# A change to a kernel

A Trainium2 kernel in Tile for eight cores. Each change is traced through the code before it is run; then its result is given, and at the end why.

## The reference

~~~python
import jax, jax.numpy as jnp
from jax import lax
import numpy as np
D_MODEL = 1024
BATCH = 1
SEQ = 512
DEPTH = 1
CHUNK = 64
LEFT_CHUNKS = 8
HEAD_DIM = 64
N_HEADS_A = 8
N_HEADS_B = 8
WIDTH_A = N_HEADS_A * HEAD_DIM
WIDTH_B = N_HEADS_B * HEAD_DIM
MAX_REL = 128
N_REL = 2 * MAX_REL + 1
QUERY_BLOCK = 128
D_FF = 2816
CONV_WIDTH = 3
IN_WIDTH = 3 * WIDTH_A + 3 * WIDTH_B + 2 * D_MODEL
EPS = 1e-6
kernel_name = "hybrid_chunked_stickbreaking_convglu_block"
def rms_norm(x, gain):
    xf = x.astype(jnp.float32)
    y = xf * lax.rsqrt(jnp.mean(xf * xf, axis=-1, keepdims=True) + EPS)
    return (y * gain.astype(jnp.float32)).astype(x.dtype)
def chunked_attention(q, k, v, q_gain, k_gain, rel_bias):
    b, s, h, dh = q.shape
    nc = s // CHUNK
    band = (LEFT_CHUNKS + 1) * CHUNK
    q = rms_norm(q, q_gain)
    k = rms_norm(k, k_gain)
    qc = q.reshape(b, nc, CHUNK, h, dh)
    pad = ((0, 0), (LEFT_CHUNKS * CHUNK, 0), (0, 0), (0, 0))
    kp = jnp.pad(k, pad).reshape(b, nc + LEFT_CHUNKS, CHUNK, h, dh)
    vp = jnp.pad(v, pad).reshape(b, nc + LEFT_CHUNKS, CHUNK, h, dh)
    kb = jnp.concatenate([kp[:, i:i + nc] for i in range(LEFT_CHUNKS + 1)], axis=2)
    vb = jnp.concatenate([vp[:, i:i + nc] for i in range(LEFT_CHUNKS + 1)], axis=2)
    scores = jnp.einsum('bnqhd,bnkhd->bnhqk', qc, kb).astype(jnp.float32) * (dh ** -0.5)
    r = jnp.arange(CHUNK)[:, None]
    key_off = jnp.arange(band)[None, :] - LEFT_CHUNKS * CHUNK
    rel = r - key_off
    idx = jnp.clip(rel, -MAX_REL, MAX_REL) + MAX_REL
    bias = rel_bias[:, idx].astype(jnp.float32)
    valid = (jnp.arange(nc)[:, None] * CHUNK + key_off) >= 0
    scores = jnp.where(valid[None, :, None, None, :], scores + bias[None, None], -jnp.inf)
    probs = jax.nn.softmax(scores, axis=-1).astype(v.dtype)
    out = jnp.einsum('bnhqk,bnkhd->bnqhd', probs, vb)
    return out.reshape(b, s, h * dh)
def stick_breaking_attention(q, k, v):
    b, s, h, dh = q.shape
    nb = s // QUERY_BLOCK
    kh = k.transpose(0, 2, 1, 3)
    vh = v.transpose(0, 2, 1, 3)
    qblocks = q.transpose(0, 2, 1, 3).reshape(b, h, nb, QUERY_BLOCK, dh).transpose(2, 0, 1, 3, 4)
    key_pos = jnp.arange(s)
    def block(args):
        qb, blk = args
        z = jnp.einsum('bhqd,bhkd->bhqk', qb, kh).astype(jnp.float32) * (dh ** -0.5)
        q_pos = blk * QUERY_BLOCK + jnp.arange(QUERY_BLOCK)
        causal = key_pos[None, :] < q_pos[:, None]
        log_keep = jnp.where(causal, -jax.nn.softplus(z), 0.0)
        log_after = lax.cumsum(log_keep, axis=3, reverse=True) - log_keep
        w = jnp.where(causal, jnp.exp(jax.nn.log_sigmoid(z) + log_after), 0.0)
        return jnp.einsum('bhqk,bhkd->bhqd', w.astype(vh.dtype), vh)
    out = lax.map(block, (qblocks, jnp.arange(nb)))
    return out.transpose(1, 0, 3, 2, 4).reshape(b, s, h * dh)
def conv_glu(x, w_up, conv_w, conv_b, w_down):
    hid = x @ w_up
    hid = lax.conv_general_dilated(
        hid, conv_w[:, None, :], window_strides=(1,),
        padding=((CONV_WIDTH - 1, 0),),
        dimension_numbers=('NWC', 'WIO', 'NWC'),
        feature_group_count=2 * D_FF) + conv_b
    gate, up = hid[..., :D_FF], hid[..., D_FF:]
    return (jax.nn.silu(gate) * up) @ w_down
def setup_float32(seed: int = 0) -> dict:
    key = jax.random.key(0)
    ks = jax.random.split(key, 16)
    f32 = jnp.float32
    nrm = lambda k, shape, scale: jax.random.normal(k, shape, f32) * scale
    return {
        "x": nrm(ks[0], (BATCH, SEQ, D_MODEL), 1.0),
        "norm1_g": 1.0 + nrm(ks[1], (DEPTH, D_MODEL), 0.02),
        "w_in": nrm(ks[2], (DEPTH, D_MODEL, IN_WIDTH), D_MODEL ** -0.5),
        "q_norm_g": 1.0 + nrm(ks[3], (DEPTH, HEAD_DIM), 0.02),
        "k_norm_g": 1.0 + nrm(ks[4], (DEPTH, HEAD_DIM), 0.02),
        "rel_bias": nrm(ks[5], (DEPTH, N_HEADS_A, N_REL), 0.2),
        "w_branch_a": nrm(ks[6], (DEPTH, WIDTH_A, D_MODEL), WIDTH_A ** -0.5),
        "w_branch_b": nrm(ks[7], (DEPTH, WIDTH_B, D_MODEL), WIDTH_B ** -0.5),
        "w_out": nrm(ks[8], (DEPTH, D_MODEL, D_MODEL), D_MODEL ** -0.5),
        "norm2_g": 1.0 + nrm(ks[9], (DEPTH, D_MODEL), 0.02),
        "w_ffn_up": nrm(ks[10], (DEPTH, D_MODEL, 2 * D_FF), D_MODEL ** -0.5),
        "ffn_conv_w": nrm(ks[11], (DEPTH, CONV_WIDTH, 2 * D_FF), CONV_WIDTH ** -0.5),
        "ffn_conv_b": nrm(ks[12], (DEPTH, 2 * D_FF), 0.01),
        "w_ffn_down": nrm(ks[13], (DEPTH, D_FF, D_MODEL), D_FF ** -0.5),
    }
def reference_float32(x, norm1_g, w_in, q_norm_g, k_norm_g, rel_bias, w_branch_a, w_branch_b,
              w_out, norm2_g, w_ffn_up, ffn_conv_w, ffn_conv_b, w_ffn_down):
    b, s, _ = x.shape
    o1 = 3 * WIDTH_A
    o2 = o1 + 3 * WIDTH_B
    for l in range(DEPTH):
        hn = rms_norm(x, norm1_g[l])
        proj = hn @ w_in[l]
        qa, ka, va = [proj[..., i * WIDTH_A:(i + 1) * WIDTH_A].reshape(b, s, N_HEADS_A, HEAD_DIM)
                      for i in range(3)]
        qb, kb, vb = [proj[..., o1 + i * WIDTH_B:o1 + (i + 1) * WIDTH_B].reshape(b, s, N_HEADS_B, HEAD_DIM)
                      for i in range(3)]
        gate_a = proj[..., o2:o2 + D_MODEL]
        gate_b = proj[..., o2 + D_MODEL:o2 + 2 * D_MODEL]
        out_a = chunked_attention(qa, ka, va, q_norm_g[l], k_norm_g[l], rel_bias[l])
        out_b = stick_breaking_attention(qb, kb, vb)
        mixed = (jax.nn.sigmoid(gate_a) * (out_a @ w_branch_a[l])
                 + jax.nn.sigmoid(gate_b) * (out_b @ w_branch_b[l]))
        x = x + mixed @ w_out[l]
        x = x + conv_glu(rms_norm(x, norm2_g[l]), w_ffn_up[l], ffn_conv_w[l],
                         ffn_conv_b[l], w_ffn_down[l])
    return x
_drawn_inputs = setup_float32
def setup_float32(seed=0):
    import zlib
    import numpy as np
    out = dict(_drawn_inputs(seed))
    spreads = {}
    factors = {'norm1_g': 5.496,
     'q_norm_g': 8.0,
     'k_norm_g': 8.0,
     'rel_bias': 4.946,
     'norm2_g': 3.915,
     'ffn_conv_b': 8.0}
    for name, (base, spread) in spreads.items():
        noise = np.random.default_rng([zlib.crc32(name.encode()), seed]).standard_normal(out[name].shape)
        drawn = base * np.exp(spread * noise) if base else spread * noise
        out[name] = __import__('jax').numpy.asarray(drawn.astype(out[name].dtype))
    for name, factor in factors.items():
        out[name] = (out[name] * factor).astype(out[name].dtype)
    return out
def setup_inputs():
    return {k: jnp.asarray(v).astype(jnp.bfloat16) for k, v in setup_float32(0).items()}
def reference(**inputs):
    out = reference_float32(**{k: v.astype(jnp.float32) for k, v in inputs.items()})
    return jax.tree.map(lambda v: v.astype(jnp.bfloat16), out)
~~~

## The kernel

This version passes the check below.

~~~python
from concourse import mybir
import concourse.bass as bass
ACT = mybir.ActivationFunctionType
V = mybir.AluOpType
BF = mybir.dt.bfloat16
F32 = mybir.dt.float32
F32R = mybir.dt.float32r
I32 = mybir.dt.int32
AXX = mybir.AxisListType.X
G8 = [list(range(8))]
KO = (0, 4, 1, 5, 2, 6, 3, 7)
NEG = -30000.0
EPS = 1e-6
FT = (128, 128, 96)
def input_shard_spec():
    return {}
def kernel(tc, ins, outs):
    E = mybir.EngineType
    with (
        tc.sbuf_pool(name="sb", bufs=1) as sb,
        tc.psum_pool(name="pa", bufs=4) as pa_,
        tc.psum_pool(name="pc", bufs=2) as pc_,
        tc.psum_pool(name="pg", bufs=1) as pg_,
        tc.psum_pool(name="pp", bufs=1) as pp_,
        tc.tile_pool(name="dr", bufs=1, space=bass.MemoryType.DRAM) as dr,
        tc.manual_schedule(engines={E.PE, E.Activation, E.DVE, E.SP}),
    ):
        body(tc, ins, outs, sb, {"a": pa_, "c": pc_, "g": pg_, "p": pp_}, dr)
def body(tc, ins, outs, sb, pools, dr):
    nc = tc.nc
    def ps(tag, shape, dt=F32):
        return pools[tag].tile(shape, dt, name="ps" + tag, tag="ps" + tag)
    def rsqrt_steps(v, y, a):
        nc.vector.tensor_scalar(out=y.bitcast(I32), in0=v.bitcast(I32), scalar1=-0.5,
                                scalar2=float(0x5F1FFFF9), op0=V.mult, op1=V.add)
        nc.vector.scalar_tensor_tensor(out=a, in0=y, scalar=0.81433713, in1=y, op0=V.mult, op1=V.mult)
        nc.vector.tensor_tensor(out=a, in0=a, in1=v, op=V.mult)
        nc.vector.scalar_tensor_tensor(out=a, in0=a, scalar=-2.16239176, in1=a, op0=V.add, op1=V.mult)
        nc.vector.scalar_tensor_tensor(out=y, in0=a, scalar=2.10235001, in1=y, op0=V.add, op1=V.mult)
    def copy(out, in_, **kw):
        nc.scalar.activation(out=out, in_=in_, func=ACT.Copy, **kw)
    x = [sb.tile([128, 1024], BF, name=f"x{t}", tag=f"x{t}") for t in range(4)]
    for t in range(4):
        nc.sync.dma_start(out=x[t][:], in_=ins["x"][0, 128 * t:128 * t + 128, :])
    st1 = sb.tile([8, 128], BF, name="st1")
    nc.scalar.dma_start(out=st1[:], in_=ins["norm1_g"][0].rearrange("(k p) -> k p", p=128))
    pid = nc.sync.partition_id()
    wsrc = ins["w_in"][0].rearrange("(t p) (j hf) -> p t j hf", p=128, hf=512)
    wq = [sb.tile([128, 6, 64], BF, name=f"wq{k}") for k in range(8)]
    for k in KO:
        nc.sync.dma_start(out=wq[k][:], in_=wsrc[:, k, 0:6, bass.ds(pid * 64, 64)])
    rbd = dr.tile([1, 512], BF, name="rbd")
    nc.sync.dma_start(out=rbd[:, 0:257], in_=ins["rel_bias"][0, bass.ds(pid, 1), :])
    nc.sync.dma_start(out=rbd[:, 257:512].unsqueeze(2),
                      in_=ins["rel_bias"][0, bass.ds(pid, 1), 256:257].unsqueeze(1).to_broadcast([1, 255, 1]))
    wg = sb.tile([128, 8, 256], BF, name="wg", tag="wg")
    gsrc = ins["w_in"][0, :, bass.ds(3072 + pid * 256, 256)].rearrange("(t p) f -> p t f", p=128)
    for c in range(2):
        nc.sync.dma_start(out=wg[:, 4 * c:4 * c + 4, :], in_=gsrc[:, 4 * c:4 * c + 4, :])
    st2 = sb.tile([10, 128], BF, name="st2")
    nc.gpsimd.memset(st2[:], 0.0)
    nc.sync.dma_start(out=st2[8:9, 0:64], in_=ins["q_norm_g"][0:1, :])
    nc.sync.dma_start(out=st2[9:10, 0:64], in_=ins["k_norm_g"][0:1, :])
    nc.sync.dma_start(out=st2[0:8, :], in_=ins["norm2_g"][0].rearrange("(k p) -> k p", p=128))
    xo = sb.tile([64, 1024], BF, name="xo")
    nc.sync.dma_start(out=xo[:], in_=ins["x"][0, bass.ds(pid * 64, 64), :])
    hk = sb.tile([128, 384], BF, name="hk")
    rap = rbd[:]
    nc.sync.dma_start(out=hk[:], in_=bass.AP(rap.tensor, rap.offset + 1, [[1, 128], [1, 384]]))
    wab = sb.tile([128, 8, 1024], BF, name="wab")
    for c in range(2):
        nc.sync.dma_start(out=wab[0:64, 4 * c:4 * c + 4, :],
                          in_=ins["w_branch_a"][0, 256 * c:256 * c + 256, :].rearrange("(h f) d -> f h d", f=64))
        nc.sync.dma_start(out=wab[64:128, 4 * c:4 * c + 4, :],
                          in_=ins["w_branch_b"][0, 256 * c:256 * c + 256, :].rearrange("(h f) d -> f h d", f=64))
    cw = sb.tile([8, 352], BF, name="cw")
    for hf in range(2):
        nc.sync.dma_start(out=cw[4 * hf:4 * hf + 3, :], in_=ins["ffn_conv_w"][0, :, bass.ds(pid * 352 + 2816 * hf, 352)])
        nc.sync.dma_start(out=cw[4 * hf + 3:4 * hf + 4, :], in_=ins["ffn_conv_b"][0:1, bass.ds(pid * 352 + 2816 * hf, 352)])
    wo = sb.tile([128, 8, 1024], BF, name="wo")
    for c in range(4):
        nc.sync.dma_start(out=wo[:, 2 * c:2 * c + 2, :],
                          in_=ins["w_out"][0, 256 * c:256 * c + 256, :].rearrange("(k p) d -> p k d", p=128))
    wu = [sb.tile([128, 2, 736], BF, name=f"wu{c}") for c in range(4)]
    for c in range(4):
        nc.gpsimd.memset(wu[c][:, :, 704:736], 0.0)
        for hf in range(2):
            nc.sync.dma_start(
                out=wu[c][:, :, 352 * hf:352 * hf + 352],
                in_=ins["w_ffn_up"][0, 256 * c:256 * c + 256, bass.ds(pid * 352 + 2816 * hf, 352)].rearrange(
                    "(k p) f -> p k f", p=128))
    zb = sb.tile([128, 512], BF, name="zb")
    nc.vector.memset(zb[:], 0.0)
    def warm(n, tag):
        junk = ps(tag, [128, 512])
        for _ in range(n):
            nc.tensor.matmul(junk[:], zb[:, 0:128], zb[:], start=True, stop=True)
    idf = sb.tile([128, 128], F32, name="idf")
    nc.gpsimd.memset(idf[:], 0.0)
    nc.gpsimd.affine_select(out=idf[:], in_=idf[:], compare_op=V.not_equal, fill=1.0, base=0,
                            pattern=[[-1, 128]], channel_multiplier=1)
    idb = sb.tile([128, 128], BF, name="idb")
    nc.vector.tensor_copy(out=idb[:], in_=idf[:])
    trif = sb.tile([128, 128], F32, name="trif")
    nc.gpsimd.memset(trif[:], -1.0)
    nc.gpsimd.affine_select(out=trif[:], in_=trif[:], compare_op=V.is_ge, fill=0.0, base=0,
                            pattern=[[-1, 128]], channel_multiplier=1)
    onef = sb.tile([128, 128], F32, name="onef")
    nc.gpsimd.memset(onef[:], 1.0)
    jb = sb.tile([128, 128], BF, name="jb")
    nc.gpsimd.memset(jb[:], 0.0)
    nc.gpsimd.affine_select(out=jb[:], in_=jb[:], compare_op=V.not_equal, fill=1.0, base=-127,
                            pattern=[[1, 128]], channel_multiplier=1)
    mkb = sb.tile([128, 128], BF, name="mkb")
    nc.gpsimd.memset(mkb[:], 0.0)
    nc.gpsimd.affine_select(out=mkb[:], in_=mkb[:], compare_op=V.is_gt, fill=NEG, base=0,
                            pattern=[[1, 128]], channel_multiplier=-1)
    epst = sb.tile([128, 1], F32, name="epst")
    nc.gpsimd.memset(epst[:], EPS)
    oneb = sb.tile([128, 64], BF, name="oneb")
    nc.gpsimd.memset(oneb[:], 1.0)
    warm(6, "p")
    spw = sb.tile([1, 1], F32, name="spw")
    nc.scalar.activation(out=spw[:], in_=zb[0:1, 0:1], func=ACT.Softplus)
    ssx = sb.tile([128, 4], F32, name="ssx")
    sqj = [sb.tile([128, 1024], BF, name=f"sqj{i}") for i in range(2)]
    xT = [sb.tile([128, 512], F32R, name=f"xT{k}", tag=f"xT{k}") for k in range(8)]
    g1 = sb.tile([128, 8], F32, name="g1")
    pts = [ps(tag, [128, 4, 256], BF) for tag in ("c", "c", "g", "p")]
    def xtr(t):
        for k in range(8):
            nc.tensor.transpose(pts[2 * (t // 2) + k // 4][:, k % 4, 128 * (t % 2):128 * (t % 2) + 128],
                                x[t][:, 128 * k:128 * k + 128], idb[:])
    def xev(h):
        s = slice(256 * h, 256 * h + 256)
        for k in range(8):
            src = pts[2 * h + k // 4][:, k % 4, :]
            if k < 4:
                nc.vector.tensor_scalar(out=xT[k][:, s], in0=src, scalar1=g1[:, k:k + 1], scalar2=None, op0=V.mult)
            else:
                copy(xT[k][:, s], src, scale=g1[:, k:k + 1])
    def xsq(t):
        nc.scalar.activation(out=sqj[0][:], in_=x[t][:], func=ACT.Square, accum_out=ssx[:, t:t + 1])
    pcc = ps("a", [128, 8], BF)
    nc.tensor.transpose(pcc[:], st1[:], idb[0:8, 0:8])
    nc.vector.tensor_copy(out=g1[:], in_=pcc[:])
    xsq(0)
    xtr(0)
    xtr(1)
    tri = sb.tile([128, 128], F32R, name="tri")
    nc.vector.tensor_copy(out=tri[:], in_=trif[:])
    neg1 = sb.tile([128, 128], F32R, name="neg1")
    nc.vector.tensor_scalar(out=neg1[:], in0=onef[:], scalar1=-1.0, scalar2=None, op0=V.mult)
    xev(0)
    xtr(2)
    xtr(3)
    xev(1)
    xsq(1)
    xsq(2)
    nc.vector.tensor_tensor_reduce(out=sqj[1][:], in0=x[3][:], in1=x[3][:], op0=V.mult, op1=V.add, scale=1.0,
                                   scalar=0.0, accum_out=ssx[:, 3:4])
    wqf = [sb.tile([128, 3, 2, 64], F32R, name=f"wqf{k}") for k in range(8)]
    for i, k in enumerate(KO):
        eng = nc.vector if i in (5, 7) else nc.gpsimd
        eng.tensor_copy(out=wqf[k][:].rearrange("p j a f -> p a j f"),
                        in_=wq[k][:].rearrange("p (a j) f -> p a j f", a=2))
    msx = sb.tile([128, 4], F32, name="msx")
    rstd = sb.tile([128, 4], F32, name="rstd")
    rstdt = sb.tile([128, 4], F32, name="rstdt")
    emx = sb.tile([128, 4], F32, name="emx")
    nc.vector.tensor_scalar(out=msx[:], in0=ssx[:], scalar1=1.0 / 1024, scalar2=EPS, op0=V.mult, op1=V.add)
    rsqrt_steps(msx[:], rstd[:], rstdt[:])
    nc.vector.tensor_scalar(out=emx[:], in0=msx[:], scalar1=EPS, scalar2=None, op0=V.mult)
    acc = [ps("a", [128, 3, 2, 64]) for t in range(4)]
    def proj(t, k):
        nc.tensor.matmul(acc[t][:].rearrange("p j a f -> p (j a f)"), xT[k][:, 128 * t:128 * t + 128],
                         wqf[k][:].rearrange("p j a f -> p (j a f)"), start=k == KO[0], stop=k == KO[7])
    for k in KO[:6]:
        for t in range(4):
            proj(t, k)
    def proj_tail(t):
        for k in KO[6:]:
            proj(t, k)
    qkb = [sb.tile([128, 2, 64], F32, name=f"qkb{t}") for t in range(4)]
    qka = [sb.tile([128, 2, 64], F32, name=f"qka{t}") for t in range(4)]
    qks = [sb.tile([128, 2, 64], F32, name=f"qks{t}") for t in range(4)]
    vv = [sb.tile([128, 2, 64], BF, name=f"vv{t}") for t in range(4)]
    ssq = sb.tile([128, 4, 2], F32, name="ssq")
    jnk = [sb.tile([128, 64], F32, name=f"jnk{t}") for t in range(8)]
    qT = sb.tile([128, 512], F32R, name="qT")
    kT = sb.tile([128, 512], F32R, name="kT")
    pq = ps("c", [128, 512])
    pk = ps("c", [128, 512])
    def ssq_k(t):
        nc.vector.tensor_tensor_reduce(out=jnk[t][:], in0=qka[t][:, 1, :], in1=qka[t][:, 1, :], op0=V.mult,
                                       op1=V.add, scale=1.0, scalar=0.0, accum_out=ssq[:, t, 1:2])
    def vcopy(t):
        copy(vv[t][:], acc[t][:, 2], scale=rstd[:, t:t + 1])
    def btr(t):
        nc.tensor.transpose(pq[64:128, 128 * t:128 * t + 128], qkb[t][:, 0, :], idf[:])
        nc.tensor.transpose(pk[64:128, 128 * t:128 * t + 128], qkb[t][:, 1, :], idf[:])
    for t in range(4):
        proj_tail(t)
        nc.vector.tensor_scalar(out=qkb[t][:], in0=acc[t][:, 0:2, 1, :], scalar1=rstd[:, t:t + 1], scalar2=None,
                                op0=V.mult)
        copy(qka[t][:], acc[t][:, 0:2, 0, :])
        nc.scalar.activation(out=jnk[4 + t][:], in_=acc[t][:, 0, 0, :], func=ACT.Square, accum_out=ssq[:, t, 0:1])
        if t == 2:
            btr(0)
    for t in range(1, 4):
        btr(t)
    pc2 = ps("g", [128, 10], BF)
    nc.tensor.transpose(pc2[:], st2[:], idb[0:10, 0:10])
    c2 = sb.tile([128, 10], F32, name="c2")
    kg = sb.tile([64, 1], F32, name="kg")
    ssq_k(0)
    ssq_k(1)
    ssq_k(2)
    ssq_k(3)
    copy(qT[64:128, :], pq[64:128, :])
    copy(kT[64:128, :], pk[64:128, :], scale=0.125)
    nc.vector.tensor_copy(out=c2[:], in_=pc2[:])
    val = sb.tile([128, 8], F32, name="val")
    rsa = sb.tile([128, 8], F32, name="rsa")
    rsat = sb.tile([128, 8], F32, name="rsat")
    nc.vector.scalar_tensor_tensor(out=val[:].rearrange("p (t j) -> p t j", j=2), in0=ssq[:], scalar=1.0 / 64,
                                   in1=emx[:].unsqueeze(2).to_broadcast([128, 4, 2]), op0=V.mult, op1=V.add)
    one = sb.tile([128, 128], F32R, name="one")
    nc.gpsimd.tensor_copy(out=one[:], in_=onef[:])
    onem = sb.tile([128, 128], BF, name="onem")
    nc.gpsimd.memset(onem[:], 1.0 / 1024)
    wgf = sb.tile([128, 8, 256], F32R, name="wgf", tag="wgf")
    dg = sb.tile([128, 4, 128], F32R, name="dg")
    nc.gpsimd.tensor_copy(out=wgf[:, 0:2, :], in_=wg[:, 0:2, :])
    for t in range(4):
        nc.gpsimd.tensor_scalar(out=dg[:, t, :], in0=idf[:], scalar1=rstd[:, t:t + 1], scalar2=None, op0=V.mult)
    for k in range(2, 8, 2):
        nc.gpsimd.tensor_copy(out=wgf[:, k:k + 2, :], in_=wg[:, k:k + 2, :])
    gt = sb.tile([128, 2, 512], BF, name="gt")
    gsc = sb.tile([128, 2, 512], F32, name="gsc", tag="gsc")
    pgs = []
    def gate_mm(c, k0, k1):
        if k0 == 0:
            pgs.append(zt[0] if c else ps("g", [128, 512]))
        for k in range(k0, k1):
            nc.tensor.matmul(pgs[c][:], wgf[:, k, 128 * c:128 * c + 128], xT[k][:], start=k == 0, stop=k == 7)
    def gate_tanh(c):
        nc.scalar.activation(out=gt[:, c, :], in_=gsc[:, c, :], func=ACT.Tanh, scale=0.5)
    pb = ps("p", [128, 512])
    for c, h0 in enumerate((256, 256, 128, 0)):
        nc.tensor.matmul(pb[:, 128 * c:128 * c + 128], hk[:, h0:h0 + 128], jb[:], start=True, stop=True)
    zt = []
    gate_mm(0, 0, 1)
    spt = [sb.tile([128, 512], F32R, name=f"spt{kt}", tag=f"spt{kt}") for kt in range(4)]
    for t in range(4):
        vcopy(t)
    for kt in range(4):
        n = 512 - 128 * kt
        z = ps("a", [128, 512])
        zt.append(z)
        nc.tensor.matmul(z[:, 0:n], kT[64:128, 128 * kt:128 * kt + 128], qT[64:128, 128 * kt:512],
                         start=True, stop=False, skip_group_check=True)
        nc.tensor.matmul(z[:, 0:128], idb[:], mkb[:], start=False, stop=True, skip_group_check=True)
        nc.scalar.activation(out=spt[kt][:, 0:n], in_=z[:, 0:n], func=ACT.Softplus)
    exw = sb.tile([1, 1], F32, name="exw")
    nc.scalar.activation(out=exw[:], in_=spt[3][0:1, 0:1].bitcast(F32), func=ACT.Exp, scale=-1.0)
    rsqrt_steps(val[:], rsa[:], rsat[:])
    nc.vector.scalar_tensor_tensor(out=kg[:], in0=c2[0:64, 8:9], scalar=-0.125, in1=c2[0:64, 9:10],
                                   op0=V.mult, op1=V.mult)
    for t in range(4):
        nc.vector.tensor_tensor(out=qks[t][:], in0=qka[t][:],
                                in1=rsa[:, 2 * t:2 * t + 2].unsqueeze(2).to_broadcast([128, 2, 64]), op=V.mult)
    bm = sb.tile([128, 512], F32, name="bm")
    nc.vector.tensor_scalar(out=bm[:], in0=pb[:], scalar1=-1.0, scalar2=None, op0=V.mult)
    nc.gpsimd.memset(bm[0:64, 448:512], -NEG)
    def cums(jt):
        m = 512 - 128 * jt
        for kt in range(jt + 1):
            n = 512 - 128 * kt
            nc.tensor.matmul(zt[kt][:, n - m:n], (tri if jt == kt else neg1)[:], spt[jt][:, 0:m],
                             start=False, stop=True, skip_group_check=True)
    cums(0)
    for t in range(4):
        nc.tensor.transpose(pk[0:64, 128 * t:128 * t + 128], qks[t][:, 1, :], idf[:])
        nc.tensor.transpose(pq[0:64, 128 * t:128 * t + 128], qks[t][:, 0, :], idf[:])
    cums(1)
    cums(2)
    cums(3)
    rbc = sb.tile([128, 512], F32, name="rbc")
    prb = ps("p", [128, 512])
    nc.tensor.matmul(prb[:], one[:], dg[:].rearrange("p t f -> p (t f)"), start=True, stop=True)
    wT = [sb.tile([128, 512], BF, name=f"wT{kt}", tag=f"wT{kt}") for kt in range(4)]
    def bexp(kt):
        n = 512 - 128 * kt
        nc.scalar.activation(out=wT[kt][:, 0:n], in_=zt[kt][:, 0:n], func=ACT.Exp)
    nc.vector.tensor_scalar(out=kT[0:64, :], in0=pk[0:64, :], scalar1=kg[:, 0:1], scalar2=None, op0=V.mult)
    nc.vector.tensor_copy(out=qT[0:64, 256:512], in_=pq[0:64, 256:512])
    nc.vector.tensor_copy(out=qT[0:64, 0:256], in_=pq[0:64, 0:256])
    for kt in range(4):
        bexp(kt)
    nc.vector.tensor_copy(out=rbc[:], in_=prb[:])
    gate_mm(0, 1, 4)
    ptile = sb.tile([128, 4, 512], BF, name="ptile")
    nmx = sb.tile([128, 4], F32, name="nmx")
    sme = sb.tile([128, 4], F32, name="sme")
    rsm = sb.tile([128, 4], F32, name="rsm")
    pT = [sb.tile([128, qt + 1, 128], BF, name=f"pT{qt}") for qt in range(4)]
    sc = {}
    def scores(qt):
        n = 128 * (qt + 1)
        s = sc[qt] = ps("c", [128, 512]) if qt > 1 else zt[2 - qt]
        nc.tensor.matmul(s[:, 0:n], qT[0:64, 128 * qt:128 * qt + 128], kT[0:64, 0:n], start=True, stop=True)
    sa = [sb.tile([128, 512], F32, name=f"sa{qt}", tag=f"spt{qt}") for qt in range(4)]
    def amax(qt):
        n = 128 * (qt + 1)
        nc.vector.tensor_tensor_reduce(out=sa[qt][:, 0:n], in0=bm[:, 512 - n:512], in1=sc[qt][:, 0:n], op0=V.add,
                                       op1=V.min, scale=1.0, scalar=3.0e38, accum_out=nmx[:, qt:qt + 1])
    def aexp(qt):
        n = 128 * (qt + 1)
        nc.scalar.activation(out=ptile[:, qt, 0:n], in_=sa[qt][:, 0:n], func=ACT.Exp, bias=nmx[:, qt:qt + 1],
                             scale=-1.0, accum_out=sme[:, qt:qt + 1])
    def anorm(qt):
        n = 128 * (qt + 1)
        nc.vector.reciprocal(out=rsm[:, qt:qt + 1], in_=sme[:, qt:qt + 1])
        nc.vector.tensor_scalar(out=ptile[:, qt, 0:n], in0=ptile[:, qt, 0:n], scalar1=rsm[:, qt:qt + 1],
                                scalar2=None, op0=V.mult)
    ppt = {}
    def ptr(qt):
        for kt in range(qt + 1):
            nc.tensor.transpose(ppt[qt][:, kt, :], ptile[:, qt, 128 * kt:128 * kt + 128], idb[:])
    def pcopy(qt):
        nc.vector.tensor_copy(out=pT[qt][:], in_=ppt[qt][:])
    oab = sb.tile([128, 512], BF, name="oab")
    scores(3)
    scores(2)
    scores(1)
    scores(0)
    amax(3)
    aexp(3)
    amax(2)
    aexp(2)
    amax(1)
    aexp(1)
    amax(0)
    aexp(0)
    gate_mm(0, 4, 8)
    pob = zt[3]
    for kt in range(4):
        nc.tensor.matmul(pob[64:128, 128 * kt:512], vv[kt][:, 1, :], wT[kt][:, 0:512 - 128 * kt],
                         start=kt == 0, stop=kt == 3, skip_group_check=True)
    copy(oab[64:128, :], pob[64:128, :])
    ppt[3] = ps("c", [128, 4, 128], BF)
    ppt[2] = ps("c", [128, 3, 128], BF)
    ppt10 = ps("c", [128, 3, 128], BF)
    ppt[1] = ppt10[:, 0:2]
    ppt[0] = ppt10[:, 2:3]
    anorm(3)
    gate_mm(1, 0, 2)
    ptr(3)
    anorm(2)
    gate_mm(1, 2, 4)
    ptr(2)
    pcopy(3)
    anorm(1)
    anorm(0)
    gate_mm(1, 4, 6)
    ptr(1)
    pcopy(2)
    ptr(0)
    pcopy(1)
    pcopy(0)
    gate_mm(1, 6, 8)
    poa = zt[2]
    for qt in (3, 2, 1, 0):
        for kt in range(qt + 1):
            nc.tensor.matmul(poa[0:64, 128 * qt:128 * qt + 128], vv[kt][:, 0, :],
                             pT[qt][:, kt, :], start=kt == 0, stop=kt == qt)
    copy(oab[0:64, :], poa[0:64, :])
    nc.vector.tensor_tensor(out=gsc[:, 0, :], in0=pgs[0][:], in1=rbc[:], op=V.mult)
    gate_tanh(0)
    nc.vector.tensor_tensor(out=gsc[:, 1, :], in0=pgs[1][:], in1=rbc[:], op=V.mult)
    gate_tanh(1)
    oar = sb.tile([128, 8, 64], BF, name="oar")
    with tc.collective(replica_groups=G8, shared_outs=[oar[:]], sems=1, stream="e1") as cc:
        (r,) = cc.sems
        i = cc.remote_dma_broadcast_einops(oar[:], oab[:], remote_sem=r, rearrange="R p (S f) -> S p R f")
        cc.wait_inc(r, i, acquire=[oar[:]])
    gtr = sb.tile([128, 8, 2, 64], BF, name="gtr")
    with tc.collective(replica_groups=G8, shared_outs=[gtr[:]], sems=1, stream="e0") as cc:
        (r,) = cc.sems
        i = cc.remote_dma_broadcast_einops(gtr[:], gt[:], remote_sem=r, rearrange="R p c (S f) -> S p R c f")
        cc.wait_inc(r, i, acquire=[gtr[:]])
    gta = gtr[:].rearrange("p r c f -> p (r c) f")
    pxo = ps("p", [128, 8, 64], BF)
    for k in range(8):
        nc.tensor.transpose(pxo[:, k, :], xo[:, 128 * k:128 * k + 128], idb[0:64, 0:64])
    pcw = ps("g", [128, 3, 8], BF)
    cst = sb.tile([128, 3, 8], F32, name="cst")
    for j in range(3):
        nc.tensor.transpose(pcw[0:FT[j], j, :], cw[:, 128 * j:128 * j + FT[j]], idb[0:8, 0:8])
    xoT = sb.tile([128, 8, 64], F32, name="xoT")
    nc.vector.tensor_copy(out=xoT[:], in_=pxo[:])
    for j in range(3):
        nc.vector.tensor_copy(out=cst[0:FT[j], j, :], in_=pcw[0:FT[j], j, :])
    eqw = sb.tile([1, 1], F32, name="eqw")
    nc.scalar.activation(out=eqw[:], in_=epst[0:1, :], func=ACT.Sqrt)
    wd = [sb.tile([FT[j], 8, 512], BF, name=f"wd{j}") for j in range(3)]
    wdsrc = ins["w_ffn_down"][0].rearrange("(r f) d -> f r d", f=352)
    def load_wd(j, c):
        nc.sync.dma_start(out=wd[j][:, 4 * c:4 * c + 4, :],
                          in_=wdsrc[128 * j:128 * j + FT[j], 4 * c:4 * c + 4, bass.ds((pid % 2) * 512, 512)])
    for j, c in [(0, 0), (0, 1)]:
        nc.gpsimd.tensor_copy(out=wd[j][:, 4 * c, 0:1], in_=oar[0:FT[j], 0, 0:1])
        load_wd(j, c)
    def wscale(k):
        nc.vector.tensor_scalar(out=wu[k // 2][:, k % 2, 0:704], in0=wu[k // 2][:, k % 2, 0:704],
                                scalar1=c2[:, k:k + 1], scalar2=None, op0=V.mult)
    for k in range(4):
        wscale(k)
    mxa = sb.tile([128, 8, 64], BF, name="mxa")
    mxb = sb.tile([128, 8, 64], BF, name="mxb")
    mx = sb.tile([128, 8, 64], BF, name="mx")
    for g in range(2):
        pba = ps("a", [128, 4, 64])
        pbb = ps("a", [128, 4, 64])
        for j in range(4):
            jj = 4 * g + j
            for h in range(8):
                nc.tensor.matmul(pba[:, j, :], wab[0:64, h, 128 * jj:128 * jj + 128], oar[0:64, h, :],
                                 start=h == 0, stop=h == 7)
                nc.tensor.matmul(pbb[:, j, :], wab[64:128, h, 128 * jj:128 * jj + 128], oar[64:128, h, :],
                                 start=h == 0, stop=h == 7)
        s = slice(4 * g, 4 * g + 4)
        nc.vector.scalar_tensor_tensor(out=mxa[:, s, :], in0=gta[:, 4 * g:4 * g + 4, :], scalar=1.0, in1=pba[:],
                                       op0=V.add, op1=V.mult)
        nc.vector.scalar_tensor_tensor(out=mxb[:, s, :], in0=gta[:, 8 + 4 * g:12 + 4 * g, :], scalar=1.0, in1=pbb[:],
                                       op0=V.add, op1=V.mult)
        nc.vector.tensor_tensor(out=mx[:, s, :], in0=mxa[:, s, :], in1=mxb[:, s, :], op=V.add)
    for k in range(4, 6):
        wscale(k)
    po = [ps("c", [128, 4, 64]) for g in range(2)]
    for kh in range(2):
        for j in range(8):
            for k in range(4 * kh, 4 * kh + 4):
                nc.tensor.matmul(po[j // 4][:, j % 4, :], wo[:, k, 128 * j:128 * j + 128], mx[:, k, :],
                                 start=k == 0 and j % 4 == 0, stop=k == 7, skip_group_check=True)
    x1b = [sb.tile([128, 4, 64], BF, name=f"x1b{g}") for g in range(2)]
    x1s = sb.tile([128, 4, 64], BF, name="x1s")
    sq1 = sb.tile([128, 8, 64], BF, name="sq1")
    x1r = sb.tile([128, 2, 8, 256], BF, name="x1r", tag="wgf")
    rsr = sb.tile([128, 8, 64], BF, name="rsr")
    pms = ps("g", [128, 64])
    for g in range(2):
        s = slice(4 * g, 4 * g + 4)
        nc.vector.scalar_tensor_tensor(out=x1b[g][:], in0=po[g][:], scalar=0.5, in1=xoT[:, s, :],
                                       op0=V.mult, op1=V.add)
        nc.scalar.activation(out=sq1[:, s, :], in_=x1b[g][:], func=ACT.Square)
        for k in range(4 * g, 4 * g + 4):
            nc.tensor.matmul(pms[:], onem[:], sq1[:, k, :], start=k == 0, stop=k == 7)
    warm(9, "p")
    for k in range(6, 8):
        wscale(k)
    rms = sb.tile([128, 64], F32, name="rms")
    rs2 = sb.tile([128, 64], BF, name="rs2")
    nc.scalar.activation(out=rms[:], in_=pms[:], func=ACT.Sqrt, bias=epst[:, 0:1])
    with nc.allow_low_precision("1/rms travels as bf16"):
        nc.vector.reciprocal(out=rs2[:], in_=rms[:])
    nc.vector.tensor_copy(out=x1s[:], in_=x1b[1][:])
    siw = sb.tile([1, 1], F32, name="siw")
    nc.scalar.activation(out=siw[:], in_=rms[0:1, 0:1], func=ACT.Silu)
    def gather(dst, src, stream):
        with tc.collective(replica_groups=G8, shared_outs=[dst], sems=1, stream=stream) as cc:
            (r,) = cc.sems
            i = cc.remote_dma_broadcast_einops(dst, src, remote_sem=r, repeat="R p f -> S p R f")
            cc.wait_inc(r, i, acquire=[dst])
    gather(x1r[:, 0], x1b[0][:].rearrange("p k f -> p (k f)"), "e20")
    gather(rsr[:], rs2[:], "e2r")
    gather(x1r[:, 1], x1s[:].rearrange("p k f -> p (k f)"), "e21")
    h2 = [sb.tile([128, 8, 64], BF, name=f"h2{k}", tag=f"xT{k}") for k in range(8)]
    for k in range(8):
        eng = nc.gpsimd if k in (3, 7) else nc.vector
        kk = k % 4
        eng.tensor_tensor(out=h2[k][:], in0=x1r[:, k // 4, :, 64 * kk:64 * kk + 64], in1=rsr[:], op=V.mult)
    for j, c in [(1, 0), (1, 1), (2, 0), (2, 1)]:
        nc.gpsimd.tensor_copy(out=wd[j][:, 4 * c, 0:1], in_=x1r[0:FT[j], 1, 0, 0:1])
        load_wd(j, c)
    actr = [sb.tile([FT[j], 8, 128], BF, name=f"actr{j}", tag=f"x{j}") for j in range(3)]
    dpid = nc.vector.partition_id()
    res = sb.tile([128, 4, 2, 64], BF, name="res")
    pd = [None, None]
    on = [sb.tile([128, 256], BF, name=f"on{c}") for c in range(2)]
    hps = []
    def up(j):
        hp = [ps("a", [128, 512]), ps("a", [128, 512])]
        hps.append(hp)
        for ks in ((0, 4), (4, 8)) if j == 0 else ((0, 8),):
            for hf in range(2):
                for k in range(*ks):
                    up_mm(hp[hf][:], j, hf, k, slice(0, 512))
    def up_mm(dst, j, hf, k, s):
        c0 = 352 * hf + 128 * j
        nc.tensor.matmul(dst, wu[k // 2][:, k % 2, c0:c0 + 128], h2[k][:].rearrange("p r f -> p (r f)")[:, s],
                         start=k == 0, stop=k == 7)
    def taps(j, hf, src, t0, t1, h0, yf, yo):
        f = FT[j]
        w = lambda i: cst[0:f, j, 4 * hf + i:4 * hf + i + 1]
        nc.scalar.activation(out=yf[0:f, t0:t1], in_=src[0:f, t0 - h0:t1 - h0], func=ACT.Identity,
                             scale=w(2), bias=w(3))
        a = max(t0, 1)
        nc.vector.scalar_tensor_tensor(out=yf[0:f, a:t1], in0=src[0:f, a - 1 - h0:t1 - 1 - h0], scalar=w(1),
                                       in1=yf[0:f, a:t1], op0=V.mult, op1=V.add)
        a = max(t0, 2)
        if yo is not yf and t0 == 0:
            nc.gpsimd.tensor_copy(out=yo[0:f, 0:2], in_=yf[0:f, 0:2])
        nc.vector.scalar_tensor_tensor(out=yo[0:f, a:t1], in0=src[0:f, a - 2 - h0:t1 - 2 - h0], scalar=w(0),
                                       in1=yf[0:f, a:t1], op0=V.mult, op1=V.add)
    def yf_tile(j, hf):
        return sb.tile([128, 512], F32, name=f"yf{hf}{j}", tag=f"spt{2 * hf + j % 2}")
    def silu(j, y):
        sg = sb.tile([128, 512], BF, name=f"sg{j}", tag=f"wT{j}")
        nc.scalar.activation(out=sg[0:FT[j], :], in_=y[0:FT[j], :], func=ACT.Silu)
        return sg
    def at_tile(j):
        return sb.tile([FT[j], 4, 2, 128], BF, name=f"at{j}")
    def glu(j, at, sg, u, g0, g1, both):
        def v(t):
            r = t[0:FT[j], 128 * g0:128 * g1].rearrange("p (g t) -> p g t", t=128)
            return r.unsqueeze(2).to_broadcast([FT[j], g1 - g0, 2, 128]) if both else r
        nc.vector.tensor_tensor(out=at[:, g0:g1] if both else at[:, g0:g1, 0, :], in0=v(sg), in1=v(u), op=V.mult)
    def exchange(j, at):
        with tc.collective(replica_groups=G8, shared_outs=[actr[j][:]], sems=1, stream=f"e3{j}") as cc:
            (r,) = cc.sems
            i = cc.remote_dma_broadcast_einops(actr[j][:], at[:].rearrange("p g h t -> p (g h t)"), remote_sem=r,
                                               rearrange="R p (S f) -> S p R f")
            cc.wait_inc(r, i, acquire=[actr[j][:]])
    def down(j, c):
        for r8 in range(8):
            nc.tensor.matmul(pd[c][:], actr[j][:, r8, :], wd[j][:, r8, 256 * c:256 * c + 256],
                             start=False, stop=j == 2 and r8 == 7, skip_group_check=True)
    for j in range(2):
        up(j)
        if j == 0:
            nc.vector.tensor_copy(
                out=res[:].rearrange("p k r f -> p r k f"),
                in_=x1r[:].rearrange("p c r q -> p (c r q)")[:, bass.ds((dpid % 2) * 2048 + (dpid // 2) * 512, 512)]
                .rearrange("p (r k f) -> p r k f", r=2, k=4))
        y = yf_tile(j, 0)
        taps(j, 0, hps[j][0], 0, 512, 0, y, y)
        yf = yf_tile(j, 1)
        u = sb.tile([128, 512], BF, name=f"yb{j}")
        taps(j, 1, hps[j][1], 0, 512, 0, yf, u)
        sg = silu(j, y)
        at = at_tile(j)
        glu(j, at, sg, u, 0, 4, False)
        nc.gpsimd.tensor_copy(out=at[:, :, 1, :], in_=at[:, :, 0, :])
        exchange(j, at)
    h0 = ps("a", [128, 512])
    for k in range(8):
        up_mm(h0[:], 2, 0, k, slice(0, 512))
    h1 = [ps("a", [128, 258]) for _ in range(2)]
    for i, s in enumerate((slice(0, 256), slice(254, 512))):
        for k in range(8):
            up_mm(h1[i][:, 0:s.stop - s.start], 2, 1, k, s)
    y = yf_tile(2, 0)
    yf = yf_tile(2, 1)
    u = sb.tile([128, 512], BF, name="yb2")
    at = at_tile(2)
    taps(2, 0, h0, 0, 512, 0, y, y)
    taps(2, 1, h1[0], 0, 256, 0, yf, u)
    taps(2, 1, h1[1], 256, 512, 254, yf, u)
    sg = silu(2, y)
    glu(2, at, sg, u, 0, 2, True)
    glu(2, at, sg, u, 2, 4, True)
    exchange(2, at)
    for c in range(2):
        pd[c] = ps("c", [128, 256])
        for k in range(2):
            nc.tensor.matmul(pd[c][:, 128 * k:128 * k + 128], res[:, 2 * c + k].rearrange("p r f -> p (r f)"), idb[:],
                             start=k == 0, stop=False, skip_group_check=True)
    for j in range(3):
        for c in range(2):
            down(j, c)
    ot = outs[0][0].rearrange("(g p) (h f) -> p g h f", p=128, h=2)
    for c in range(2):
        if c == 0:
            nc.vector.tensor_copy(out=on[c][:], in_=pd[c][:])
        else:
            copy(on[c][:], pd[c][:])
        onr = sb.tile([128, 8, 256], BF, name=f"onr{c}", tag=("gsc", "wg")[c])
        gather(onr[:], on[c][:], f"e4{c}")
        ov = onr[:].rearrange("p (g h) f -> p g h f", h=2)
        for hf in range(2):
            nc.sync.dma_start(out=ot[:, :, hf, 256 * c:256 * c + 256], in_=ov[:, :, hf, :])
~~~

## The check

Each version is built for the chip and then run in the instruction-level simulator with its race detector on. The run must end, and the outputs must be finite and agree with the reference within bounds. A version can fail by a data race, a semaphore race, a deadlock, NaN or inf, wrong values, a read of memory that it has not written, or a refusal by the build. The simulator fills memory that was never written with NaN and refuses most reads of bytes that still belong to an earlier tile. Tile gives a tile its slot at its first write; tiles of one tag take their slots in the order in which the code first writes them, while other ready work may be reordered; a deadlock over slots is found when the kernel is built.

## Change 1, to the kernel above

~~~diff
--- before.py
+++ after.py
@@ -78,17 +78,22 @@
         nc.sync.dma_start(out=cw[4 * hf:4 * hf + 3, :], in_=ins["ffn_conv_w"][0, :, bass.ds(pid * 352 + 2816 * hf, 352)])
         nc.sync.dma_start(out=cw[4 * hf + 3:4 * hf + 4, :], in_=ins["ffn_conv_b"][0:1, bass.ds(pid * 352 + 2816 * hf, 352)])
     wo = sb.tile([128, 8, 1024], BF, name="wo")
-    for c in range(4):
+    def load_wo(c):
         nc.sync.dma_start(out=wo[:, 2 * c:2 * c + 2, :],
                           in_=ins["w_out"][0, 256 * c:256 * c + 256, :].rearrange("(k p) d -> p k d", p=128))
+    load_wo(0)
+    load_wo(1)
     wu = [sb.tile([128, 2, 736], BF, name=f"wu{c}") for c in range(4)]
-    for c in range(4):
-        nc.gpsimd.memset(wu[c][:, :, 704:736], 0.0)
+    def load_wu(c):
         for hf in range(2):
             nc.sync.dma_start(
                 out=wu[c][:, :, 352 * hf:352 * hf + 352],
                 in_=ins["w_ffn_up"][0, 256 * c:256 * c + 256, bass.ds(pid * 352 + 2816 * hf, 352)].rearrange(
                     "(k p) f -> p k f", p=128))
+    for c in range(4):
+        nc.gpsimd.memset(wu[c][:, :, 704:736], 0.0)
+    load_wu(0)
+    load_wu(1)
     zb = sb.tile([128, 512], BF, name="zb")
     nc.vector.memset(zb[:], 0.0)
     def warm(n, tag):
@@ -225,43 +230,44 @@
     rsat = sb.tile([128, 8], F32, name="rsat")
     nc.vector.scalar_tensor_tensor(out=val[:].rearrange("p (t j) -> p t j", j=2), in0=ssq[:], scalar=1.0 / 64,
                                    in1=emx[:].unsqueeze(2).to_broadcast([128, 4, 2]), op0=V.mult, op1=V.add)
-    one = sb.tile([128, 128], F32R, name="one")
-    nc.gpsimd.tensor_copy(out=one[:], in_=onef[:])
     onem = sb.tile([128, 128], BF, name="onem")
     nc.gpsimd.memset(onem[:], 1.0 / 1024)
     wgf = sb.tile([128, 8, 256], F32R, name="wgf", tag="wgf")
-    dg = sb.tile([128, 4, 128], F32R, name="dg")
-    nc.gpsimd.tensor_copy(out=wgf[:, 0:2, :], in_=wg[:, 0:2, :])
-    for t in range(4):
-        nc.gpsimd.tensor_scalar(out=dg[:, t, :], in0=idf[:], scalar1=rstd[:, t:t + 1], scalar2=None, op0=V.mult)
-    for k in range(2, 8, 2):
+    for k in range(0, 8, 2):
         nc.gpsimd.tensor_copy(out=wgf[:, k:k + 2, :], in_=wg[:, k:k + 2, :])
+    rsh = sb.tile([128, 4], F32, name="rsh")
+    nc.gpsimd.tensor_scalar(out=rsh[:], in0=rstd[:], scalar1=0.5, scalar2=None, op0=V.mult)
+    gtt = [sb.tile([128, 256], BF, name=f"gtt{t}") for t in range(4)]
     gt = sb.tile([128, 2, 512], BF, name="gt")
-    gsc = sb.tile([128, 2, 512], F32, name="gsc", tag="gsc")
-    pgs = []
-    def gate_mm(c, k0, k1):
-        if k0 == 0:
-            pgs.append(zt[0] if c else ps("g", [128, 512]))
+    pgs = [None, None]
+    def gate_mm(t, k0, k1):
         for k in range(k0, k1):
-            nc.tensor.matmul(pgs[c][:], wgf[:, k, 128 * c:128 * c + 128], xT[k][:], start=k == 0, stop=k == 7)
-    def gate_tanh(c):
-        nc.scalar.activation(out=gt[:, c, :], in_=gsc[:, c, :], func=ACT.Tanh, scale=0.5)
+            nc.tensor.matmul(pgs[t // 2][:, 256 * (t % 2):256 * (t % 2) + 256], xT[k][:, 128 * t:128 * t + 128],
+                             wgf[:, k, :], start=k == 0, stop=k == 7, skip_group_check=True)
+    def gate_tanh(t):
+        nc.scalar.activation(out=gtt[t][:], in_=pgs[t // 2][:, 256 * (t % 2):256 * (t % 2) + 256], func=ACT.Tanh,
+                             scale=rsh[:, t:t + 1])
+    def gate_tr(t):
+        for c in range(2):
+            nc.tensor.transpose(pgt[:, c, 128 * t:128 * t + 128], gtt[t][:, 128 * c:128 * c + 128], idb[:])
     pb = ps("p", [128, 512])
     for c, h0 in enumerate((256, 256, 128, 0)):
         nc.tensor.matmul(pb[:, 128 * c:128 * c + 128], hk[:, h0:h0 + 128], jb[:], start=True, stop=True)
     zt = []
-    gate_mm(0, 0, 1)
     spt = [sb.tile([128, 512], F32R, name=f"spt{kt}", tag=f"spt{kt}") for kt in range(4)]
-    for t in range(4):
-        vcopy(t)
+    vcopy(0)
+    vcopy(1)
     for kt in range(4):
         n = 512 - 128 * kt
-        z = ps("a", [128, 512])
+        z = ps("a" if kt else "g", [128, 512])
         zt.append(z)
         nc.tensor.matmul(z[:, 0:n], kT[64:128, 128 * kt:128 * kt + 128], qT[64:128, 128 * kt:512],
                          start=True, stop=False, skip_group_check=True)
         nc.tensor.matmul(z[:, 0:128], idb[:], mkb[:], start=False, stop=True, skip_group_check=True)
         nc.scalar.activation(out=spt[kt][:, 0:n], in_=z[:, 0:n], func=ACT.Softplus)
+        if kt < 2:
+            vcopy(kt + 2)
+    pgs[0] = ps("a", [128, 512])
     exw = sb.tile([1, 1], F32, name="exw")
     nc.scalar.activation(out=exw[:], in_=spt[3][0:1, 0:1].bitcast(F32), func=ACT.Exp, scale=-1.0)
     rsqrt_steps(val[:], rsa[:], rsat[:])
@@ -279,16 +285,13 @@
             n = 512 - 128 * kt
             nc.tensor.matmul(zt[kt][:, n - m:n], (tri if jt == kt else neg1)[:], spt[jt][:, 0:m],
                              start=False, stop=True, skip_group_check=True)
-    cums(0)
     for t in range(4):
         nc.tensor.transpose(pk[0:64, 128 * t:128 * t + 128], qks[t][:, 1, :], idf[:])
         nc.tensor.transpose(pq[0:64, 128 * t:128 * t + 128], qks[t][:, 0, :], idf[:])
+    cums(0)
     cums(1)
     cums(2)
     cums(3)
-    rbc = sb.tile([128, 512], F32, name="rbc")
-    prb = ps("p", [128, 512])
-    nc.tensor.matmul(prb[:], one[:], dg[:].rearrange("p t f -> p (t f)"), start=True, stop=True)
     wT = [sb.tile([128, 512], BF, name=f"wT{kt}", tag=f"wT{kt}") for kt in range(4)]
     def bexp(kt):
         n = 512 - 128 * kt
@@ -296,10 +299,6 @@
     nc.vector.tensor_scalar(out=kT[0:64, :], in0=pk[0:64, :], scalar1=kg[:, 0:1], scalar2=None, op0=V.mult)
     nc.vector.tensor_copy(out=qT[0:64, 256:512], in_=pq[0:64, 256:512])
     nc.vector.tensor_copy(out=qT[0:64, 0:256], in_=pq[0:64, 0:256])
-    for kt in range(4):
-        bexp(kt)
-    nc.vector.tensor_copy(out=rbc[:], in_=prb[:])
-    gate_mm(0, 1, 4)
     ptile = sb.tile([128, 4, 512], BF, name="ptile")
     nmx = sb.tile([128, 4], F32, name="nmx")
     sme = sb.tile([128, 4], F32, name="sme")
@@ -335,15 +334,15 @@
     scores(2)
     scores(1)
     scores(0)
-    amax(3)
-    aexp(3)
-    amax(2)
-    aexp(2)
-    amax(1)
-    aexp(1)
-    amax(0)
-    aexp(0)
-    gate_mm(0, 4, 8)
+    bexp(0)
+    bexp(1)
+    for i, qt in enumerate((3, 2, 1, 0)):
+        amax(qt)
+        aexp(qt)
+        if i < 2:
+            bexp(i + 2)
+    gate_mm(0, 0, 8)
+    gate_tanh(0)
     pob = zt[3]
     for kt in range(4):
         nc.tensor.matmul(pob[64:128, 128 * kt:512], vv[kt][:, 1, :], wT[kt][:, 0:512 - 128 * kt],
@@ -354,32 +353,37 @@
     ppt10 = ps("c", [128, 3, 128], BF)
     ppt[1] = ppt10[:, 0:2]
     ppt[0] = ppt10[:, 2:3]
+    pgs[1] = zt[0]
     anorm(3)
-    gate_mm(1, 0, 2)
+    gate_mm(1, 0, 4)
     ptr(3)
     anorm(2)
-    gate_mm(1, 2, 4)
+    gate_mm(1, 4, 8)
+    gate_tanh(1)
     ptr(2)
     pcopy(3)
     anorm(1)
     anorm(0)
-    gate_mm(1, 4, 6)
+    gate_mm(2, 0, 4)
     ptr(1)
     pcopy(2)
     ptr(0)
     pcopy(1)
     pcopy(0)
-    gate_mm(1, 6, 8)
+    gate_mm(2, 4, 8)
+    gate_tanh(2)
     poa = zt[2]
     for qt in (3, 2, 1, 0):
         for kt in range(qt + 1):
             nc.tensor.matmul(poa[0:64, 128 * qt:128 * qt + 128], vv[kt][:, 0, :],
                              pT[qt][:, kt, :], start=kt == 0, stop=kt == qt)
     copy(oab[0:64, :], poa[0:64, :])
-    nc.vector.tensor_tensor(out=gsc[:, 0, :], in0=pgs[0][:], in1=rbc[:], op=V.mult)
-    gate_tanh(0)
-    nc.vector.tensor_tensor(out=gsc[:, 1, :], in0=pgs[1][:], in1=rbc[:], op=V.mult)
-    gate_tanh(1)
+    gate_mm(3, 0, 8)
+    gate_tanh(3)
+    pgt = ps("p", [128, 2, 512], BF)
+    for t in range(4):
+        gate_tr(t)
+    nc.vector.tensor_copy(out=gt[:], in_=pgt[:])
     oar = sb.tile([128, 8, 64], BF, name="oar")
     with tc.collective(replica_groups=G8, shared_outs=[oar[:]], sems=1, stream="e1") as cc:
         (r,) = cc.sems
@@ -409,9 +413,13 @@
     def load_wd(j, c):
         nc.sync.dma_start(out=wd[j][:, 4 * c:4 * c + 4, :],
                           in_=wdsrc[128 * j:128 * j + FT[j], 4 * c:4 * c + 4, bass.ds((pid % 2) * 512, 512)])
-    for j, c in [(0, 0), (0, 1)]:
-        nc.gpsimd.tensor_copy(out=wd[j][:, 4 * c, 0:1], in_=oar[0:FT[j], 0, 0:1])
-        load_wd(j, c)
+    for c in (2, 3):
+        nc.gpsimd.tensor_copy(out=wo[:, 2 * c, 0:1], in_=oar[:, 0, 0:1])
+        load_wo(c)
+    for c in (2, 3):
+        nc.gpsimd.tensor_copy(out=wu[c][:, 0, 0:1], in_=oar[:, 0, 0:1])
+        nc.gpsimd.tensor_copy(out=wu[c][:, 0, 352:353], in_=oar[:, 0, 0:1])
+        load_wu(c)
     def wscale(k):
         nc.vector.tensor_scalar(out=wu[k // 2][:, k % 2, 0:704], in0=wu[k // 2][:, k % 2, 0:704],
                                 scalar1=c2[:, k:k + 1], scalar2=None, op0=V.mult)
@@ -436,8 +444,6 @@
         nc.vector.scalar_tensor_tensor(out=mxb[:, s, :], in0=gta[:, 8 + 4 * g:12 + 4 * g, :], scalar=1.0, in1=pbb[:],
                                        op0=V.add, op1=V.mult)
         nc.vector.tensor_tensor(out=mx[:, s, :], in0=mxa[:, s, :], in1=mxb[:, s, :], op=V.add)
-    for k in range(4, 6):
-        wscale(k)
     po = [ps("c", [128, 4, 64]) for g in range(2)]
     for kh in range(2):
         for j in range(8):
@@ -445,7 +451,6 @@
                 nc.tensor.matmul(po[j // 4][:, j % 4, :], wo[:, k, 128 * j:128 * j + 128], mx[:, k, :],
                                  start=k == 0 and j % 4 == 0, stop=k == 7, skip_group_check=True)
     x1b = [sb.tile([128, 4, 64], BF, name=f"x1b{g}") for g in range(2)]
-    x1s = sb.tile([128, 4, 64], BF, name="x1s")
     sq1 = sb.tile([128, 8, 64], BF, name="sq1")
     x1r = sb.tile([128, 2, 8, 256], BF, name="x1r", tag="wgf")
     rsr = sb.tile([128, 8, 64], BF, name="rsr")
@@ -458,14 +463,13 @@
         for k in range(4 * g, 4 * g + 4):
             nc.tensor.matmul(pms[:], onem[:], sq1[:, k, :], start=k == 0, stop=k == 7)
     warm(9, "p")
-    for k in range(6, 8):
+    for k in range(4, 6):
         wscale(k)
     rms = sb.tile([128, 64], F32, name="rms")
     rs2 = sb.tile([128, 64], BF, name="rs2")
     nc.scalar.activation(out=rms[:], in_=pms[:], func=ACT.Sqrt, bias=epst[:, 0:1])
     with nc.allow_low_precision("1/rms travels as bf16"):
         nc.vector.reciprocal(out=rs2[:], in_=rms[:])
-    nc.vector.tensor_copy(out=x1s[:], in_=x1b[1][:])
     siw = sb.tile([1, 1], F32, name="siw")
     nc.scalar.activation(out=siw[:], in_=rms[0:1, 0:1], func=ACT.Silu)
     def gather(dst, src, stream):
@@ -474,14 +478,16 @@
             i = cc.remote_dma_broadcast_einops(dst, src, remote_sem=r, repeat="R p f -> S p R f")
             cc.wait_inc(r, i, acquire=[dst])
     gather(x1r[:, 0], x1b[0][:].rearrange("p k f -> p (k f)"), "e20")
+    gather(x1r[:, 1], x1b[1][:].rearrange("p k f -> p (k f)"), "e21")
     gather(rsr[:], rs2[:], "e2r")
-    gather(x1r[:, 1], x1s[:].rearrange("p k f -> p (k f)"), "e21")
+    for k in range(6, 8):
+        wscale(k)
     h2 = [sb.tile([128, 8, 64], BF, name=f"h2{k}", tag=f"xT{k}") for k in range(8)]
     for k in range(8):
         eng = nc.gpsimd if k in (3, 7) else nc.vector
         kk = k % 4
         eng.tensor_tensor(out=h2[k][:], in0=x1r[:, k // 4, :, 64 * kk:64 * kk + 64], in1=rsr[:], op=V.mult)
-    for j, c in [(1, 0), (1, 1), (2, 0), (2, 1)]:
+    for j, c in [(0, 0), (0, 1), (1, 0), (1, 1), (2, 0), (2, 1)]:
         nc.gpsimd.tensor_copy(out=wd[j][:, 4 * c, 0:1], in_=x1r[0:FT[j], 1, 0, 0:1])
         load_wd(j, c)
     actr = [sb.tile([FT[j], 8, 128], BF, name=f"actr{j}", tag=f"x{j}") for j in range(3)]
@@ -496,7 +502,12 @@
         for ks in ((0, 4), (4, 8)) if j == 0 else ((0, 8),):
             for hf in range(2):
                 for k in range(*ks):
-                    up_mm(hp[hf][:], j, hf, k, slice(0, 512))
+                    if j == 0:
+                        c0 = 352 * hf
+                        nc.tensor.matmul(hp[hf][:], wu[k // 2][:, k % 2, c0:c0 + 128],
+                                         x1r[:, k // 4, :, 64 * (k % 4):64 * (k % 4) + 64], start=k == 0, stop=k == 7)
+                    else:
+                        up_mm(hp[hf][:], j, hf, k, slice(0, 512))
     def up_mm(dst, j, hf, k, s):
         c0 = 352 * hf + 128 * j
         nc.tensor.matmul(dst, wu[k // 2][:, k % 2, c0:c0 + 128], h2[k][:].rearrange("p r f -> p (r f)")[:, s],
@@ -544,6 +555,11 @@
                 out=res[:].rearrange("p k r f -> p r k f"),
                 in_=x1r[:].rearrange("p c r q -> p (c r q)")[:, bass.ds((dpid % 2) * 2048 + (dpid // 2) * 512, 512)]
                 .rearrange("p (r k f) -> p r k f", r=2, k=4))
+            for hf in range(2):
+                hs = sb.tile([128, 512], F32, name=f"hs{hf}")
+                nc.vector.tensor_tensor(out=hs[:], in0=hps[0][hf][:], in1=rsr[:].rearrange("p r f -> p (r f)"),
+                                        op=V.mult)
+                hps[0][hf] = hs
         y = yf_tile(j, 0)
         taps(j, 0, hps[j][0], 0, 512, 0, y, y)
         yf = yf_tile(j, 1)
~~~

### Trace

1. Hunks in order.
 - `load_wo`, `load_wu`: only c = 0, 1 load at the start; c = 2, 3 load later. Touches `wo`, `wu`.
 - Gates: `one`, `dg`, `gsc` go; `rsh`, `gtt`, `gate_tr` arrive; `pgs` is indexed by t // 2.
 - `zt[0]` moves from tag psa to psg; `pgs[0]` takes a psa tile; `vcopy(2)`, `vcopy(3)` move into the kt loop.
 - `cums(0)` moves behind the transposes; `rbc` and `prb` go.
 - The four `bexp` calls move from before the scores to after them, two between the `amax`/`aexp` pairs.
 - Gate matmuls, tanh and `pgt` (psp) are re-placed.
 - Late loads wait on `oar`; all `wd` loads wait on `x1r`.
 - `x1s` goes; gathers e21 and e2r swap; `wscale` 4 to 7 move.
 - `up(0)` takes raw `x1r`; the `hs` tiles multiply by `rsr` afterwards.

2. Late loads. `wo[:, 2 * c, 0:1]` is written by gpsimd from `oar`, then the DMA overwrites it, so the write orders the DMA after the exchange. For c = 2 the DMA fills k = 4, 5; for c = 3, k = 6, 7. All come before the `po` matmuls in the code. For `wu[2]`, both halves have a token column (0 and 352) and each DMA covers its half. `wscale(4)` to `wscale(7)` come later in the code, before `up`. The pad 704:736 is still set to zero. Closed.

3. psa slots. Four slots hold `acc[0..3]`. z1 needs one: `vcopy(0)` and `vcopy(1)` precede the loop. z2 takes the second. z3 needs `acc[2]`, whose last reader `vcopy(2)` is issued at kt = 0. `pgs[0]` needs `acc[3]`, read last by `vcopy(3)` at kt = 1. No reader stands behind the tile that waits for it, so there is no cycle. psg: `pts`, `pc2`, z0, `pcw`, `pms`; `pc2` is released by the copy to `c2`, before the loop. psp: `pb`, then `pgt`, then `pxo`; `pb` is read by `bm`. Closed.

4. Gates. For t = 0 the matmul writes `pgs[0][:, 0:256]` from K = 128 rows of `xT` times `wgf[:, k, :]`, 256 columns, both F32R. t = 1 writes 256:512 with a new start in the same bank; group t = 0 is complete by then. The Trainium skill says a start clears the bank's bits, not its data, so t = 0's values remain. t = 2, 3 write `zt[0]`, which no later score uses. `scale=rsh[:, t:t + 1]` is 0.5 × rstd per token, and tokens are the partitions here, so the scaling is right. `gate_tr` turns [token, feature] back into [feature, token]; `pgt` is 2 × 512 × 2 = 2048 bytes, one bank. `gt[:]` is fully copied before the exchange. Closed.

5. The moved `bexp`. Which buffer does it read, and who last wrote it? `bexp(kt)` reads `zt[kt][:, 0:n]` with n = 512, 384, 256, 128. The unchanged line in `scores` is `s = sc[qt] = ps("c", [128, 512]) if qt > 1 else zt[2 - qt]`. By hand:
 - `scores(3)`, `scores(2)`: own psc tiles.
 - `scores(1)`: `zt[1][:, 0:256]`, start=True.
 - `scores(0)`: `zt[2][:, 0:128]`, start=True.
 After these come `bexp(0)`, `bexp(1)`, `amax(3)`, `aexp(3)`, `bexp(2)`, and so on. Formerly `bexp(1)` and `bexp(2)` were traced before the scores; the write-after-read dependency protected them. Now the scores are traced first, so Tile orders the reads after the writes.
 Could the stick-breaking logits survive? `start=True` overwrites columns 0:256 of `zt[1]`; only 256:384 keep the logits. In `zt[2]` columns 0:128 are lost. No copy of `zt` is kept elsewhere. So `wT[1][:, 0:256]` becomes exp of the branch A score product, and `wT[2][:, 0:128]` likewise. This is ordered, so there is no race, and every byte read is written.

6. What do those values look like? The product is q · k with `qT` rows holding `qks` (q divided by its rms) and `kT` scaled by `kg` = -0.125 × q gain × k gain. Both gains are near 8, since the factor is 8.0, so `kg` is near -8. The dot of two 64-long vectors of unit rms has a spread near 8. The product therefore has a spread near 64, of either sign, without bias, mask or maximum subtracted. fp32 exp overflows above about 88, which is about 1.4 spreads: some 8 percent of the 128 × 256 entries. `func=ACT.Exp` in `bexp` has no bias and scale 1. So `wT[1]` holds inf in thousands of places on every core.
 Next, `pob` multiplies `vv[1]` by `wT[1]`: inf times values of either sign, summed over 128 keys, gives inf and NaN. `copy(oab[64:128, :], ...)` carries them into the exchange and the output.

7. The psc tiles: `scores(3)` and `scores(2)` take both slots after `pq` and `pk` are read by the `kT`, `qT` copies; `ppt[3]` waits for `amax(3)`. No cycle.

8. `up(0)`: `x1r[:, k // 4, :, 64 * (k % 4):...]` gives 8 × 64 = 512 columns; `wu` is scaled by the gain, and the per-token 1/rms factors out of the contraction, so `hs` = product × `rsr` equals the former. `taps` reads rows 0:128 of `hs`, all written. For j = 1, 2 `h2` is still used. `x1b[1]` is a sent source that nothing rewrites. Closed.

9. Space: added 2048 (`gtt`) + 4096 (`hs`) + 16 (`rsh`) = 6160 bytes per partition; removed 512 + 2048 + 2048 + 512 = 5120 (`one`, `dg`, `rbc`, `x1s`); tag gsc keeps 4096 for `onr0`. Net growth is 1040 bytes. A rough sum of the tiles comes to about 203 KiB against the 208 KiB the Trainium skill gives as usable. In whole KiB: inputs and weights before the projections about 65, constants and `sqj` 8, `xT` to `kT` about 42, gates through `pT` about 36, exchanges and mixing about 10, `wd` 24, the remainder about 18. The sum shows no overflow, though it leaves little margin.

10. Weighing. The loads, gates, slots and late scaling close. The overwrite of `zt[1]` and `zt[2]` before `bexp` reads them is met on every schedule, since the dependencies fix that order. Its first symptom should be inf out of Exp in `wT[1]`, turning to NaN in `pob`, rather than finite wrong values.

Verdict before the run: it produces NaN or inf (chance of passing: 3 in 100).

### Result

The version produced NaN or inf.

~~~text
concourse.bass_interp.WorkerFailure: Worker process crashed during simulation: 1 (exit code 1), 2 (exit code 1), 3 (exit code 1), 4 (exit code 1), 5 (exit code 1), 6 (exit code 1), 7 (exit code 1), 8 (exit code 1)
Worker 1 raised bass_rust.NonfiniteError: dt.float32@psa_450_set:[[512, 128], [1, 384]]_acted has 2833 nonfinite elements, 5.763753255208334%
(The other workers' errors are in this exception's `raised`, and on stderr.)
~~~

## Why change 1 failed

Another version passed the same check. Against the failing version (the hunks that bear on the fault; 4 others are left out):

~~~diff
--- before.py
+++ after.py
@@ -305,9 +304,14 @@
     rsm = sb.tile([128, 4], F32, name="rsm")
     pT = [sb.tile([128, qt + 1, 128], BF, name=f"pT{qt}") for qt in range(4)]
     sc = {}
+    s10 = ps("p", [128, 384])
     def scores(qt):
         n = 128 * (qt + 1)
-        s = sc[qt] = ps("c", [128, 512]) if qt > 1 else zt[2 - qt]
+        if qt > 1:
+            s = ps("c", [128, 512])
+        else:
+            s = s10[:, 0:256] if qt else s10[:, 256:384]
+        sc[qt] = s
         nc.tensor.matmul(s[:, 0:n], qT[0:64, 128 * qt:128 * qt + 128], kT[0:64, 0:n], start=True, stop=True)
     sa = [sb.tile([128, 512], F32, name=f"sa{qt}", tag=f"spt{qt}") for qt in range(4)]
     def amax(qt):
~~~

The message reports 2833 nonfinite float32 elements in an activation over a psa tile of 128 rows by 384 columns: 2833 / 49152 = 5.76 percent. That shape fits `bexp(1)`, n = 384, reading `zt[1]`. The function is not printed, but the only other activation of that width on a psa tile is the Softplus of the same `zt[1]`, whose inputs the change leaves as they were in the passing kernel.

The cause is code order. The change moves `bexp(kt)` behind the scores, while `scores` keeps `zt[2 - qt]` for qt of 1 and 0. `scores(1)` writes `zt[1][:, 0:256]` with `start=True`, and the PSUM page says such a matmul overwrites. Tile then orders the Exp after that write, so it reads branch A products. With gains near 8, `kg` is near -8 and the products spread near 64, beyond fp32 Exp's range of about 88 for some entries: 2833 / 32768 is 8.6 percent of the 256 columns. `zt[2][:, 0:128]` is lost likewise.

In the passing kernel all four `bexp` calls stood before `scores`, so the logits were already in `wT`.

The repair's `s10 = ps("p", [128, 384])` and the new branches in `scores` put both scores in one psp bank apart from `zt`, so the logits survive. This cures the fault.

A chip would be harmed too: the code itself destroys the logits, in an order the dependencies enforce (not run).

The trace in hindsight. Step 5 decided it: it ran `scores(1)` and `scores(0)` by hand against the moved `bexp` calls and found columns 0:256 of `zt[1]` overwritten. Step 6 turned that into overflow. Its "some 8 percent of the 128 × 256 entries" meets 2833 / 32768 = 8.6 percent, and all eight workers crashed, as "on every core" foretold. The NaN in `pob` was not reached, since the simulator stopped at the activation (not run). The result shows that the build accepted the kernel, so the rough space sum of step 9 and the slot order of steps 3 and 7 raised no refusal. The late loads and `hs` scaling are not settled by this run, which stopped before them; the other version passes, but four of its hunks are not printed, so whether it keeps them unchanged is not shown.

To carry over. When reads of a PSUM tile are moved later in a Tile kernel, check each unchanged line that reuses that tile: a `start=True` matmul now ahead of the reads destroys their data in the columns it writes, in perfect order.
